# A change to a kernel

A Trainium2 kernel in raw Bass. Each change is traced through the code before it is run; then its result is given, and at the end why.

## The inputs

From the reference program:

~~~python
D_MODEL = 2048
BATCH = 1
SEQ = 512
DEPTH = 1
DEC_BATCH = 1
DEC_SEQ = 32
PAST_LEN = 512
CHUNK = 64
CONV_DIM = D_MODEL // 2
CONV_WIDTH = 31
GLA_HEADS = 4
GLA_DK = D_MODEL // 16
GLA_DV = D_MODEL // 8
GLA_RANK = 16
GLA_TAU = 16.0
QK_DIM = GLA_HEADS * GLA_DK
V_DIM = GLA_HEADS * GLA_DV
IN_COLS = 2 * CONV_DIM + 2 * QK_DIM + 2 * V_DIM + GLA_RANK
PEER_HEADS = 8
PEER_NKEYS = 128
PEER_TOPK = 16
PEER_DKEY = 256
PEER_BLOCK = 128
N_EXPERTS = PEER_NKEYS * PEER_NKEYS
LN_EPS = 1e-5
ALPHA = (2.0 * DEPTH) ** 0.25
BETA = (8.0 * DEPTH) ** -0.25
kernel_name = 'hymba_conformer_gla_peer_stream'
_drawn_inputs = setup_inputs
def setup_inputs(seed: int = 0) -> dict:
    key = jax.random.key(seed)
    ks = jax.random.split(key, 24)
    nrm = lambda i, shape, s: jax.random.normal(ks[i], shape, jnp.float32) * s
    dsc = D_MODEL ** -0.5
    w_in = jnp.concatenate([
        nrm(0, (DEPTH, D_MODEL, CONV_DIM), dsc * BETA),
        nrm(1, (DEPTH, D_MODEL, CONV_DIM), dsc),
        nrm(2, (DEPTH, D_MODEL, 2 * QK_DIM), dsc),
        nrm(3, (DEPTH, D_MODEL, V_DIM), dsc * BETA),
        nrm(4, (DEPTH, D_MODEL, V_DIM + GLA_RANK), dsc),
    ], axis=-1)
    return {
        'x_prompt': nrm(5, (BATCH, SEQ, D_MODEL), 1.0),
        'x_sample': nrm(6, (DEC_BATCH, DEC_SEQ, D_MODEL), 1.0),
        'state_conv': nrm(7, (DEPTH, DEC_BATCH, CONV_WIDTH - 1, CONV_DIM), 0.5),
        'state_gla': nrm(8, (DEPTH, DEC_BATCH, GLA_HEADS, GLA_DK, GLA_DV), 0.5),
        'w_in': w_in,
        'conv_w': nrm(9, (DEPTH, CONV_WIDTH, CONV_DIM), CONV_WIDTH ** -0.5),
        'conv_b': nrm(10, (DEPTH, CONV_DIM), 0.02),
        'conv_ln_g': 1.0 + nrm(11, (DEPTH, CONV_DIM), 0.02),
        'conv_ln_b': nrm(12, (DEPTH, CONV_DIM), 0.02),
        'gla_gate_w': nrm(13, (DEPTH, GLA_RANK, QK_DIM), GLA_RANK ** -0.5),
        'gla_gate_b': 1.0 + nrm(14, (DEPTH, QK_DIM), 0.1),
        'gla_norm_g': 1.0 + nrm(15, (DEPTH, V_DIM), 0.02),
        'w_out': nrm(16, (DEPTH, D_MODEL, D_MODEL), dsc * BETA),
        'ln1_g': 1.0 + nrm(17, (DEPTH, D_MODEL), 0.02),
        'ln1_b': nrm(18, (DEPTH, D_MODEL), 0.02),
        'peer_w_query': nrm(19, (DEPTH, D_MODEL, PEER_HEADS * PEER_DKEY), dsc),
        'peer_sub_keys': nrm(20, (DEPTH, PEER_HEADS, 2, PEER_NKEYS, PEER_DKEY // 2), (PEER_DKEY // 2) ** -0.5),
        'peer_u': nrm(21, (DEPTH, N_EXPERTS, D_MODEL), dsc),
        'peer_v': nrm(22, (DEPTH, N_EXPERTS, D_MODEL), BETA),
        'ln2_g': 1.0 + nrm(23, (DEPTH, D_MODEL), 0.02),
        'ln2_b': jax.random.normal(jax.random.fold_in(key, 99), (DEPTH, D_MODEL), jnp.float32) * 0.02,
    }
def setup_inputs(seed=0):
    import zlib
    import numpy as np
    out = dict(_drawn_inputs(seed))
    spreads = {}
    factors = {'conv_ln_g': 3.089,
     'conv_ln_b': 3.152,
     'gla_norm_g': 3.164,
     'ln2_g': 2.882,
     'ln2_b': 2.846}
    for name, (base, spread) in spreads.items():
        noise = np.random.default_rng([zlib.crc32(name.encode()), seed]).standard_normal(out[name].shape)
        drawn = base * np.exp(spread * noise) if base else spread * noise
        out[name] = __import__('jax').numpy.asarray(drawn.astype(out[name].dtype))
    for name, factor in factors.items():
        out[name] = (out[name] * factor).astype(out[name].dtype)
    return out
~~~

## The kernel

This version passes the check below. Parts that the changes do not touch are left out, as marked.

~~~python
from contextlib import ExitStack
import numpy as np
import concourse.bass as bass
from concourse import mybir
from concourse.alu_op_type import AluOpType as ALU
F32 = mybir.dt.float32
F32R = mybir.dt.float32r
BF16 = mybir.dt.bfloat16
U32 = mybir.dt.uint32
I32 = mybir.dt.int32
ACT = mybir.ActivationFunctionType
AX = mybir.AxisListType.X
P = 128
# ... lines 14 to 19 stand in the diff
CT = CONV // P
NPAD = CW - 1
EXT = NPAD + TP + NPAD + TS
YL = EXT - NPAD
HEADS, DK, DV, RANK = 4, 128, 256, 16
TAU = 16.0
CH = 64
NC = TP // CH
PH, NKEY, TOPK = 8, 128, 16
TT = 5
# ... lines 30 to 37 left out
XSLOTS = SLOTS // NB
ALL = SLOTS + XSLOTS
HB = 32
EPS = 1e-5
# ... lines 42 to 64 left out
class Counts:
    def __init__(self, eng):
        self.eng, self.base, self.loops = eng, {}, []
    def value(self, sem):
        v = self.base.get(sem.name, 0)
# ... lines 70 to 73 left out
    def inc(self, ins, sem):
        ins.then_inc(sem, 1)
        self.base[sem.name] = self.base.get(sem.name, 0) + 1
    def done(self, ins, sem):
        self.inc(ins, sem)
        self.eng.wait_ge(sem, self.value(sem))
    def lag(self, ins, sem):
        self.inc(ins, sem)
        v = self.value(sem)
# ... lines 83 to 86 left out
class _Loop:
    def __init__(self, c, n, per):
        self.c, self.n, self.per = c, n, {s.name: k for s, k in per.items()}
    def __enter__(self):
        self.fori = self.c.eng.Fori(0, self.n)
        reg = self.fori.__enter__()
        self.before = dict(self.c.base)
        self.c.loops.append((reg, self.per))
        return reg
    def __exit__(self, *e):
        self.c.loops.pop()
        if e[0] is None:
            for name in set(self.c.base) | set(self.per):
                got = self.c.base.get(name, 0) - self.before.get(name, 0)
                assert got == self.per.get(name, 0), (name, got, self.per.get(name, 0))
                self.c.base[name] = self.before.get(name, 0) + self.n * got
        return self.fori.__exit__(*e)
def program(nc, xT, w_in, w_f, w_out, w_q, u_t, v_t, conv_state, conv_w, conv_vec, gla_state,
# ... lines 105 to 107 left out
    with ctx:
# ... lines 109 to 111 left out
        def sem(name):
            return ctx.enter_context(nc.semaphore(name))
        ROW = T * 4
# ... lines 115 to 129 left out
        ident = at("ident", [P, P], F32, C0)
        ones = at("ones", [P, P], F32, C0 + 512)
        iota = at("iota", [P, P], F32, C0 + 1024)
        cvec = at("cvec", [P, 3, CT], F32, C0 + 1536)
        gb = at("gb", [P, HEADS], F32, C0 + 1632)
        ng = at("ng", [P, HEADS * 2], F32, C0 + 1664)
# ... lines 136 to 146 left out
        gw = at("gw", [RANK, HEADS, P], F32, S0 + 1792)
# ... lines 148 to 169 left out
        sum1 = at("sum1", [P, T], F32, S0 + 9344)
        sum2 = at("sum2", [P, T], F32, S0 + 11520)
        sq = at("sq", [P, T], F32, S0 + 13696)
        tmp = [at(f"tmp{u}", [P, T], F32, S0 + 15872 + u * ROW) for u in range(2)]
        NX = 8
        x2t = [at(f"x2t{u}", [P, T], F32, S0 + u * ROW) for u in range(NX)]
        SC = 4
# ... lines 177 to 179 left out
        sc = at("sc", [P, SC, TT, P], F32, o); o += SC * TT * P * 4
# ... lines 181 to 195 left out
        g_col = [at(f"g_col{i}", [P, TT, P], dt, S0 + 7840 + i * TT * P * 4) for i, dt in enumerate((F32, F32, U32))]
# ... lines 197 to 217 left out
        gath = [at(f"gath{v}", [P, D], F32, G0 + v * D * 4) for v in range(3)]
        y_x = at("y_x", [P, D], F32, G0 + 3 * D * 4)
        HG = G0 + 4 * D * 4
        assert M0 + 4 * ROW <= HG and HG + EG * ROWD <= M0 + 4 * ROW + 2 * HK * TH * 4
        y_sp = at("y_sp", [P, D], F32, HG + EG * ROWD)
        assert HG + EG * ROWD + D * 4 <= M1
# ... lines 224 to 228 left out
        fsum1 = at("fsum1", [P, T], F32, M0)
        fsum2 = at("fsum2", [P, T], F32, M0 + ROW)
        fsq = [at(f"fsq{u}", [P, T], F32, M0 + (2 + u) * ROW) for u in range(2)]
        XT = HK * TH * 4
        t1h, t1l, t2h = [at(n, [P, HK, TH], F32R, M0 + 4 * ROW + j * XT) for j, n in enumerate(("t1h", "t1l", "t2h"))]
        t2l, t4h, t4l = [at(n, [P, HK, TH], F32R, M1 + j * XT) for j, n in enumerate(("t2l", "t4h", "t4l"))]
# ... lines 235 to 237 left out
        ps = ctx.enter_context(nc.psum_tensor("ps", [P, 8, 512], F32))
# ... lines 239 to 245 left out
        dve, act = sem("dve_step"), sem("act_step")
# ... lines 247 to 263 left out
        r_s, rsq_s, rsq_u, rst_s, rmean_mm, x2n_s, x2a_s, x2h_s, x2_s, sc_set = (
# ... lines 265 to 267 left out
        inv_s, root_s = sem("inverse_variance"), sem("inverse_deviation")
# ... lines 269 to 273 left out
        h_st = [sem("h_stored0"), sem("h_stored1")]
        g_in = [sem(f"g_pair{q}_in") for q in range(EG // 2)]
        h_in = [sem(f"h_pair{q}_in") for q in range(EG // 2)]
        h_out, w_s, y_add = sem("gelu_out"), sem("w_ready"), sem("y_added")
        xt_s, xt_hi, xt_lo = sem("x_sum"), sem("x_sum_hi"), sem("x_sum_lo")
        op_sum, op_hi, op_lo, prod = sem("operand_sum"), sem("operand_hi"), sem("operand_lo"), sem("product_done")
        part_s, blk_sum, blk_h = sem("partial_moved"), sem("block_summed"), sem("block_gelu")
        pair_in = [sem(f"pair_slot{b}_in") for b in range(3)]
# ... lines 282 to 287 stand in the diff
        POOL_K = range(2, KT, 3)
        ids_s, rows_in, dlo, slot_s, y_sp_s, y_turn, y_sp_u = (
            sem("slot_ids"), sem("v_rows_laid"), sem("w_lo_split_dve"), sem("slot_added"),
            sem("slots_done"), sem("slots_turned"), sem("turned_used"))
        sh_in = [sem(f"slot_h_in{b}") for b in range(ALL // HB)]
        sv_in = [sem(f"slot_v_in{b}") for b in range(3)]
        G_TILES = range(SPARSE)
        PUTS = len(G_TILES) * TOPK
# ... lines 296 to 298 left out
        v_rows = nc.dram_tensor("v_rows", (NKEY * P, D), F32, kind="Internal").ap()
# ... lines 300 to 306 left out
        NZ, NCV, NO, NQ = 6 * HEADS, 2 * CT, KT, 2 * PH
        A_OUT, A_Q, A_U = NZ + NCV, NZ + NCV + NO, NZ + NCV + NO + NQ
        BLK = 10
        assert BLK * HEADS == A_OUT and 2 * HEADS == CT
        A_V = A_U + KU
        D0 = A_V
        halves = [slice(h * TH, (h + 1) * TH) for h in range(2)]
        e_state, e_sample = NPAD + TP, NPAD + TP + NPAD
        LAST = HEADS - 1
        def n_conv(c):
            return A_OUT - 4 if c == CT - 1 else BLK * (c // 2) + 2 * (c % 2)
        def n_head(h, j):
            return BLK * h + 4 + j - (2 if h == LAST and j < 4 else 0)
        chunks = [(c, c * CH, CH) for c in range(NC)] + [(NC, TP, TS)]
        def parts(a):
            return a.rearrange("p (h t) -> p h t", h=2)
        def zr(u):
# ... lines 324 to 329 stand in the diff
        TURN = 2
        def f(ap):
            return ap.bitcast(F32)
        def raw(t, half):
            w = (wraw[:, 1], wraw[:, 0], wraw2[:])[t % 3]
            return w[:, half * HK:(half + 1) * HK]
        def op_part(w, q):
            return w[:, q // 2, (q % 2) * HK:(q % 2 + 1) * HK]
        def x_part(a, c, h):
            return a[:, c * HK:(c + 1) * HK, halves[h]]
# ... lines 340 to 346 left out
        def hblk(i, r, h):
            return hb[:, i % 2, r, halves[h]]
        block = ctx.enter_context(nc.Block())
        @block.sync
        def _(sp):
# ... lines 352 to 363 left out
            for dst, src in ((ident, ident_in), (iota, iota_in), (cvec, conv_vec), (gb, gate_b), (ng, norm_g),
# ... lines 365 to 374 left out
            for i, p in enumerate((i_last + 2, i_last + 3, i_last + 1, i_last + 4)):
# ... lines 376 to 395 left out
            def v_rows_in(g, m):
                for d in range(2):
                    to = v_dst[g, m, d] if isinstance(g, int) else v_dst[bass.ds(g, 1), m, d].rearrange("o j e c -> (o j) e c")
                    fr = v_src[g, m, d] if isinstance(g, int) else v_src[bass.ds(g, 1), m, d].rearrange("o j e c -> (o j) e c")
                    load(to, fr, rows_in)
# ... lines 401 to 482 left out
        def _(pool):
            nc.gpsimd.memset(ones[:], 1.0).then_inc(ones_set, 1)
            def lo(n, u, freed):
# ... lines 486 to 488 left out
                for k in range(0, KT, 4):
                    part = slice(k, k + 4)
                    ins = nc.gpsimd.tensor_tensor(wl[:, u, part], wraw[:, u, part], f(wh[:, u, part]), ALU.subtract)
# ... lines 492 to 499 left out
            for c in range(CT):
                pool.wait_ge(mixh_s, c + 3)
                nc.gpsimd.tensor_tensor(ml[:, c], yf[:, c], f(mh[:, c]), ALU.subtract).then_inc(mixc_s, 1)
            lo_pairs(A_OUT // 2 + 1, A_Q // 2)
            lo(A_Q, 0, A_Q - 1)
            pool.wait_ge(rst_s, 1)
            lo(A_Q + 1, 1, A_Q)
            for k in range(KT):
                pool.wait_ge(x2h_s, k + 1)
                nc.gpsimd.tensor_tensor(xl[:, k], x2t[k % NX][:], f(xh[:, k]), ALU.subtract).then_inc(x2_s, 1)
# ... lines 510 to 524 left out
            for b in range(NB):
                to, fr = slice(b * TS, (b + 1) * TS), slice(b * XSLOTS, (b + 1) * XSLOTS)
                for dst, src in ((x_ids, r_ids), (x_hid, r_hid), (x_gate, r_gate)):
                    nc.gpsimd.dma_start(dst[to], src[:, fr]).then_inc(pk_s, 16)
# ... lines 529 to 552 left out
            pool.wait_ge(root_s, HEADS + 4)
            for i, k in enumerate(POOL_K):
                nc.gpsimd.tensor_tensor(acc[:, k], acc[:, k], fsum1[:], ALU.subtract).then_inc(n2_pool, 1)
                pool.wait_ge(n2_pool, 2 * i + 1)
                nc.gpsimd.tensor_tensor(acc[:, k], acc[:, k], fsum2[:], ALU.mult).then_inc(n2_pool, 1)
        @block.tensor
        def _(pe):
            mat = nc.tensor.matmul
            def job(u, n, ah, al, out, waits, first_k=None, ks=range(KT), begin=True, end=True, split=None):
# ... lines 562 to 566 left out
                for k in ks:
                    if first_k:
                        first_k(k)
                    for w, m in ((wh, ah), (wh, al), (wl, ah)):
                        for h in range(2):
                            ins = mat(out[:, h], w[:, u, k], m[:, k, halves[h]],
# ... lines 573 to 577 left out
            for k in range(KT):
                if k % 4 == 0:
                    pe.wait_ge(x_in[k // 4], 16)
                for h in range(2):
                    ins = mat(ps[0:RANK, 4 + h, 0:TH], wf_raw[:, k], x_raw[:, k, halves[h]],
                              start=(k == 0), stop=(k == KT - 1))
            ins.then_inc(f_mm, 1)
            def mean_mm(s1, s2, b, wait, value, done):
                pe.wait_ge(wait, value)
                for j, s in enumerate((s1, s2)):
# ... lines 588 to 593 stand in the diff
                if c % 2:
                    return [(sg_s if gate else glu_s, c)]
                return [(z_out, 3 * c if gate else 3 * c - 1)] if c else []
            def conv_piece(h, i):
                c, gate, q = 2 * h + 2 + i // 8, i // 4 % 2, i % 4
                if h == LAST:
                    if i < 8:
                        head_job(h, 4 + i // 4, ks=range(4 * q, 4 * q + 4), begin=(q == 0), end=(q == 3))
# ... lines 602 to 605 left out
                job(gate, n_conv(c) + gate, xh, xl, zr(gate), conv_waits(c, gate),
                    ks=range(4 * q, 4 * q + 4), begin=(q == 0), end=(q == 3))
            def head_job(h, j, **part):
# ... lines 609 to 612 left out
                job(j % 2, n_head(h, j), xh, xl, zr(j % 2), w, **part)
            def vg_pieces(h, i):
                j, q = 2 + i // 2, i % 2
                if h == LAST and j >= 4:
                    c, gate = CT - 1, j - 4
                    job(gate, n_conv(c) + gate, xh, xl, zr(gate), conv_waits(c, gate),
# ... lines 619 to 621 left out
            def gates(h):
                pe.wait_ge(f_out, 1)
                pe.wait_ge(consts_in, 16 * 9)
                if h:
                    pe.wait_ge(inv_s, h)
                for i in range(2):
                    ins = mat(ps[:, 4 + i, 0:TH], gw[:, h], flr[:, halves[i]], start=True, stop=True)
                ins.then_inc(gz_mm, 1)
            def gla(h):
# ... lines 631 to 634 left out
                for l in range(7):
# ... lines 636 to 644 left out
                    for c, t0, n in chunks:
# ... lines 646 to 648 left out
                        ins = mat(ps[0:n, bank, col:col + n], a[:, t0:t0 + n], m[:, t0:t0 + n],
# ... lines 650 to 654 left out
                for c in range(NC):
                    for v in range(2):
                        col = (c % 2) * DV + v * P
                        ins = nc.tensor.transpose(ps[0:CH, 4 + c // 2, col:col + P],
                                                  z[:, 2 + v, c * CH:(c + 1) * CH], ident[:])
# ... lines 660 to 662 left out
                for v in range(2):
                    ins = nc.tensor.transpose(ps[0:TS, 4, v * P:v * P + P], z[:, 2 + v, TP:T], ident[:])
# ... lines 665 to 668 left out
                for c, t0, n in chunks:
                    ins = nc.tensor.transpose(ps[0:n, 4 + c // 4, (c % 4) * P:(c % 4) * P + P],
                                              ke[0][:, t0:t0 + n], ident[:])
# ... lines 672 to 674 left out
                for c in range(NC):
                    ins = mat(ps[:, 4 + c // 2, (c % 2) * DV:(c % 2 + 1) * DV], kdN[:, c], vN[:, c],
# ... lines 677 to 680 left out
                mat(ps[:, 4, 0:DV], kdN[0:TS, NC], vN[0:TS, NC], start=True, stop=True).then_inc(p_mm, 1)
# ... lines 682 to 686 left out
                def o_scores(v):
                    for c, t0, n in chunks:
                        mat(o_ps(v, c, t0, n), vN[0:n, c, v * P:(v + 1) * P], scT[0:n, c, 0:n],
                            start=(c == 0 or (c == NC and v == 0)), stop=False)
                def o_states(v):
                    for c, t0, n in chunks[1:]:
                        ins = mat(o_ps(v, c, t0, n), state[:, c % NC, v * P:(v + 1) * P], qe[1][:, t0:t0 + n],
# ... lines 694 to 704 left out
                for i in range(2):
                    for v in range(2):
                        ins = mat(ps[:, 4 + i, 0:TH], ones[:], ke[v][:, halves[i]], start=(v == 0), stop=(v == 1))
                ins.then_inc(rs_mm, 1)
                if h == LAST:
                    pe.wait_ge(z_out, NZ)
                    mean_mm(csum1, csum2, 0, cst_s, 1, cmean_mm)
# ... lines 712 to 717 left out
            for c in range(2):
                for gate in range(2):
                    job(gate, n_conv(c) + gate, xh, xl, zr(gate), conv_waits(c, gate))
            for h in range(HEADS):
# ... lines 722 to 729 left out
            for u in range(2):
                job(u, A_OUT + u, mh, ml, zr(u), [(stat_s, 1)], w_out_k, ks=range(CT, KT), end=False)
            for k in range(CT - 4):
                for u in range(2):
                    job(u, A_OUT + u, mh, ml, zr(u), [], w_out_k, ks=range(k, k + 1), begin=False, end=False)
            for u in range(2):
                job(u, A_OUT + u, mh, ml, zr(u), [], w_out_k, ks=range(CT - 4, CT), begin=False)
# ... lines 737 to 743 stand in the diff
                job(u, n + A_Q, xh, xl, zr(u), [(q_out, n - 1)])
            def key_scores(u, n):
                pe.wait_ge(q_out, n + 1)
                if not (isinstance(n, int) and n < 2):
                    pe.wait_ge(s_out, n - 1)
                for tt, (t0, m) in enumerate(TOPK_TILES):
                    o_ps = ps[0:m, 4 + 2 * u, tt * P:tt * P + P] if tt < 4 else ps[0:m, 5 + 2 * u, 0:P]
                    key = skT[:, n] if isinstance(n, int) else skT[:, bass.ds(n, 1)].rearrange("p o c -> p (o c)")
                    ins = mat(o_ps, qT[:, u, t0:t0 + m], key, start=True, stop=True)
                ins.then_inc(s_mm, 1)
            for k in range(KT - 6):
                for u in range(2):
                    job(u, A_Q + u, xh, xl, zr(u), [(r_s, NO)], x2_k, ks=range(k, k + 1), begin=(k == 0), end=False)
            for u in range(2):
                job(u, A_Q + u, xh, xl, zr(u), [], x2_k, ks=range(KT - 6, KT), begin=False)
# ... lines 759 to 767 left out
            with pe.Fori(0, KU // 4) as i:
                for w in range(4):
                    n = i * 4 + w
                    job(w % 2, n + A_U, xh, xl, zr(w % 2), [(h_out, n + 1)])
            def product(kind, ready, waits, bh, bl, q):
# ... lines 773 to 776 left out
                for k in range(HK):
                    for w, m in ((ah, bh), (ah, bl), (al, bh)):
                        ins = mat(bank(kind), w[:, k], m[:, k], start=(k == 0 and w is ah and m is bh),
                                  stop=(k == HK - 1 and w is al))
                ins.then_inc(prod, 1)
            def pair(i, first=False):
                n = [n_op(kind, 0) + 1 if first else i * 7 + j for j, kind in enumerate((1, 2, 4, 5, 6, 3, 7))]
# ... lines 784 to 802 left out
            def v_products(v, u, d, e, out, begin, end):
                for w, m in ((wh, Wh[v]), (wh, Wl[v]), (wl, Wh[v])):
                    ins = mat(out, w[:, u, d * EG + e], m[:, e],
# ... lines 806 to 846 left out
            for m in range(EG):
                v_tile(NG - 2, 0, m // 2, m % 2)
                if m < 4:
                    if m:
                        pe.wait_ge(y_sp_u, m)
                    for j in range(4):
                        k = 4 * m + j
                        ins = nc.tensor.transpose(ps[:, TURN, j * P:(j + 1) * P], y_sp[:, k * P:(k + 1) * P], ident[:])
                    ins.then_inc(y_turn, 1)
            pe.wait_ge(y_sp_u, 4)
            pe.wait_ge(y_sp_s, 2)
            for k in range(KT):
# ... lines 859 to 865 stand in the diff
            go = nc.scalar.activation
            def hi(n, u, freed):
                a.wait_ge(w_in_s[u], n * 8 + (16 - 8 * u))
                if freed is not None:
                    a.wait_ge(mm, freed)
                go(wh[:, u], wraw[:, u], ACT.Copy).then_inc(whi, 1)
            a.sem_inc(h_out, 2)
            for i in range(4):
                a.wait_ge(x_in[i], 16)
                go(xh[:, 4 * i:4 * i + 4], x_raw[:, 4 * i:4 * i + 4], ACT.Copy).then_inc(x_hi, 1)
            hi(0, 0, None)
            hi(1, 1, None)
            a.wait_ge(f_mm, 1)
            go(parts(flr[:]), ps[0:RANK, 4:6, 0:TH], ACT.Copy).then_inc(f_out, 1)
            a.wait_ge(consts_in, 16 * 9)
# ... lines 881 to 889 stand in the diff
            a.wait_ge(x_lo, 4)
            a.dma_start(cst[:], conv_state).then_inc(cst_in, 16)
            def conv_value(c):
                n = n_conv(c)
                a.wait_ge(mm, n + 1)
                hi(n + 2, 0, None)
            def conv_gate(c):
                n, e = n_conv(c) + 1, c % 2
# ... lines 898 to 913 left out
            def evict(h, j):
# ... lines 915 to 920 left out
                go(parts(z[:, j]), zr(j % 2), ACT.Silu if j >= 4 else ACT.Copy,
                   scale=DK ** -0.5 if j == 0 else 1.0).then_inc(z_out, 1)
                hi(n + 2, j % 2, n + 1)
            def decay(h, l):
                a.wait_ge(dist_s, 7 * h + l + 1)
                n = TP if l == 0 else T
                go(dist[l % 2][:, 0:n], dist[l % 2][:, 0:n], ACT.Exp, scale=1.0 / TAU).then_inc(decay_s, 1)
            def gla(h):
                nxt = 2 * h + 2 if h + 1 < HEADS else None
# ... lines 930 to 934 left out
                C.done(go(parts(qe[0][:]), yr(0), ACT.Abs, bias=gb[:, h:h + 1]), gz_ra)
                C.done(go(qe[0][:], qe[0][:], ACT.Exp, scale=-1.0), act)
# ... lines 937 to 949 left out
                go(qe[0][:], bcum[:], ACT.Exp, scale=1.0 / TAU).then_inc(decay_s, 1)
# ... lines 951 to 955 left out
                go(dist[0][:], dist[0][:], ACT.Exp, scale=1.0 / TAU).then_inc(decay_s, 1)
# ... lines 957 to 961 left out
                go(vN[:, 0:NC].rearrange("p (b c) v -> p b (c v)", c=2), ps[0:CH, 4:8, :], ACT.Copy).then_inc(vt_out, 1)
                a.wait_ge(vt_mm, 2 * h + 2)
                go(vN[0:TS, NC], ps[0:TS, 4, 0:DV], ACT.Copy).then_inc(vt_out, 1)
                a.wait_ge(kt_mm, h + 1)
                go(kdN[:, 0:NC].rearrange("p (b c) v -> p b (c v)", c=4), ps[0:CH, 4:6, :], ACT.Copy)
                go(kdN[0:TS, NC], ps[0:TS, 6, 0:P], ACT.Copy).then_inc(kt_out, 1)
# ... lines 968 to 979 left out
                if h + 1 < HEADS:
                    gla_state_in(h + 1)
                for v in range(2):
                    go(z[:, 2 + v, 0:TP], ps[:, 4 + v, :], ACT.Copy)
                    go(ke[v][:, 0:TP], ps[:, 4 + v, :], ACT.Square)
                go(z[:, 2:4, TP:T], ps[:, 6, 0:2 * TS].rearrange("p (v t) -> p v t", v=2), ACT.Copy)
# ... lines 986 to 988 left out
                if not nxt:
# ... lines 990 to 994 left out
                    a.wait_ge(st_out, 32 * HEADS)
                    for i in range(2):
                        r = slice(i * CT // 2, (i + 1) * CT // 2)
# ... lines 998 to 1004 left out
            for h in range(HEADS):
                gla(h)
            a.wait_ge(head_out, HEADS)
# ... lines 1008 to 1010 left out
            for i in range(2):
                if i:
                    root(sum2, HEADS)
                go(mh[:, CT + 4 * i:CT + 4 * i + 4], hf[:, 4 * i:4 * i + 4], ACT.Copy).then_inc(mixh_s, 1)
            for c in range(CT + 1):
                if c < CT:
                    a.wait_ge(ycn_s, c + 1)
                    go(yf[:, c], yf[:, c], ACT.Silu, scale=cvec[:, 1, c:c + 1],
                       bias=cvec[:, 2, c:c + 1]).then_inc(ysilu_s, 1)
                if c:
                    a.wait_ge(ysilu_s, c)
                    go(mh[:, c - 1], yf[:, c - 1], ACT.Copy).then_inc(mixh_s, 1)
            with C.loop(NO // 2, {}) as i:
                for u in range(2):
                    n = i * 2 + u
                    a.wait_ge(mm, n + (A_OUT + 1))
                    hi(n + (A_OUT + 2), u, None)
                    a.wait_ge(r_s, n + 1)
                    a.wait_ge(rsq_u, n + 1)
                    go(sq[:], r1[:, bass.ds(n, 1)].rearrange("p o t -> p (o t)"), ACT.Square).then_inc(rsq_s, 1)
                    a.wait_ge(zero_set, 1)
# ... lines 1032 to 1038 stand in the diff
                    go(x2t[k % NX][:], x2t[k % NX][:], ACT.Identity, scale=lvec[:, 0, k:k + 1],
                       bias=lvec[:, 1, k:k + 1]).then_inc(x2a_s, 1)
                if k:
                    a.wait_ge(x2a_s, k)
                    go(xh[:, k - 1], x2t[(k - 1) % NX][:], ACT.Copy).then_inc(x2h_s, 1)
            a.wait_ge(sc_set, 1)
            def q_evict(u, n, hi_next):
                a.wait_ge(mm, n + (A_Q + 1))
                if not (isinstance(n, int) and n < 2):
                    a.wait_ge(s_mm, n - 1)
                go(parts(qT[:, u]), zr(u), ACT.Copy).then_inc(q_out, 1)
                if hi_next:
                    hi(n + (A_Q + 2), u, None)
            def score_evict(n, slot, first=False):
# ... lines 1053 to 1055 left out
                go(sc[:, slot, 0:4].rearrange("p q k -> p (q k)"), ps[:, 4 + 2 * (slot % 2), :], ACT.Copy)
                go(sc[0:TS, slot, 4], ps[0:TS, 5 + 2 * (slot % 2), 0:P], ACT.Copy).then_inc(s_out, 1)
# ... lines 1058 to 1069 left out
            def u_tile(n, w, first):
# ... lines 1071 to 1073 left out
                C.done(go(parts(hb[:, w // 2, w % 2]), zr(w % 2), ACT.Gelu), h_out)
# ... lines 1075 to 1078 left out
            def x_sum_hi(to, n):
                a.wait_ge(xt_s, n)
                go(to, xt_raw[:], ACT.Copy).then_inc(xt_hi, 1)
            def op_round(kind, i):
# ... lines 1083 to 1092 left out
                go(op_part(wh, q), op_src(kind, i), ACT.Copy).then_inc(op_hi, 1)
# ... lines 1094 to 1097 left out
            C.base[h_out.name] = 2
# ... lines 1099 to 1121 left out
            for i in range(NP):
# ... lines 1123 to 1125 left out
                go(hblk(i, 0, 0), bank(1), ACT.Copy).then_inc(part_s, 1)
# ... lines 1127 to 1138 left out
            for e in range(EG):
                a.wait_ge(wp_s, e + 1)
                go(Wh[0][:, e], wt[e % 2][:], ACT.Copy).then_inc(wh_s, 1)
# ... lines 1142 to 1145 left out
            def w_round(g, v, es):
                for e in es:
                    a.wait_ge(wp_s, g * EG + (EG + e + 1))
                    go(Wh[v][:, e], wt[e % 2][:], ACT.Copy).then_inc(wh_s, 1)
# ... lines 1150 to 1156 left out
                    v_rounds(i * 2 + v, 1 - v)
            v_rounds(NG - 2, 1)
            for m in range(EG):
                n = (NG - 1) * EG + m
                if m + 2 < EG:
                    hi(A_V + n + 2, m % 2, A_V + 2 * n + 2)
                for k in (2 * m, 2 * m + 1):
                    a.wait_ge(y_add, AHEAD + (NG - 1) * KT + k + 1)
# ... lines 1165 to 1172 stand in the diff
                else:
                    a.wait_ge(n2_dve, k + 1 - len([j for j in POOL_K if j < k]))
                go(acc[:, k], acc[:, k], ACT.Identity, scale=lvec[:, 2, k:k + 1],
                   bias=lvec[:, 3, k:k + 1]).then_inc(n2_out, 1)
            a.wait_ge(y_st, 16 * (KT // 2))
            a.wait_ge(st_out, 32 * HEADS)
            a.wait_ge(cst_out, 32)
            a.wait_ge(g_zero, 16 * 2 * NG)
# ... lines 1181 to 1183 left out
        def _(v_):
            C = Counts(v_)
            tt_, ts_, stt_, cp = (nc.vector.tensor_tensor, nc.vector.tensor_scalar,
# ... lines 1187 to 1190 left out
            C.base[y_add.name] = AHEAD
            v_.sem_inc(rsq_u, 1)
            C.base[rsq_u.name] = 1
            for i in range(4):
                s = slice(4 * i, 4 * i + 4)
                v_.wait_ge(x_hi, i + 1)
                C.inc(tt_(xl[:, s], x_raw[:, s], f(xh[:, s]), ALU.subtract), x_lo)
# ... lines 1198 to 1208 left out
            def gla(h):
# ... lines 1210 to 1214 left out
                C.done(ts_(parts(bcum[:]), yr(0), gb[:, h:h + 1], 0.0, ALU.add, ALU.min), gz_rd)
# ... lines 1216 to 1220 left out
                C.done(tt_(ke[0][:], bcum[:], qe[0][:], ALU.subtract), dve)
                C.done(nc.vector.tensor_tensor_scan(bcum[:], keep[:], ke[0][:], 0.0, ALU.mult, ALU.add), dve)
                def distances(l):
                    b, n, m = blocks(bcum, l)
                    d, _, _ = blocks(dist[l % 2], l)
                    mid = b[:, :, 0, m - 1:m].to_broadcast([P, n, m])
                    tt_(d[:, :, 0], mid, b[:, :, 0], ALU.subtract)
                    C.done(tt_(d[:, :, 1], b[:, :, 1], mid, ALU.subtract), dist_s)
                def take_scores(l):
                    v_.wait_ge(sc_mm, 7 * h + l + 1)
                    b = 4 + 2 * (l % 2)
                    m8 = masks[:, l:l + 1].to_broadcast([CH, NC, CH])
# ... lines 1233 to 1258 left out
                tt_(dist[0][:, 0:TP].rearrange("p (c t) -> p c t", c=NC),
                    end[:, :, CH - 1:CH].to_broadcast([P, NC, CH]), end, ALU.subtract)
                C.done(tt_(dist[0][:, TP:T], bcum[:, T - 1:T].to_broadcast([P, TS]), bcum[:, TP:T], ALU.subtract),
# ... lines 1262 to 1282 left out
                for c in range(1, NC):
                    e = c * CH + CH - 1
                    C.done(stt_(state[:, c + 1], state[:, c], qe[0][:, e:e + 1],
# ... lines 1286 to 1289 left out
                C.done(stt_(s_new[:], state[:, 0], qe[0][:, T - 1:T], ps[:, 4, 0:DV], ALU.mult, ALU.add), p_out)
                conv_add_square(c1)
                if h == HEADS - 1:
# ... lines 1293 to 1299 left out
                C.done(ts_(parts(qe[0][:]), yr(0), 1.0 / DV, EPS, ALU.mult, ALU.add), dve)
                C.done(nc.vector.reciprocal(qe[0][:], qe[0][:]), inv_s)
                if h == LAST:
                    v_.wait_ge(cmean_mm, 1)
                    variance(CONV, sum1, sum2, sq, zr)
                    v_.sem_inc(stat_s, 1)
                v_.wait_ge(root_s, C.base[inv_s.name])
                for v in range(2):
                    C.done(stt_(z[:, 2 + v], z[:, 2 + v], ng[:, 2 * h + v:2 * h + v + 1], qe[0][:],
                                ALU.mult, ALU.mult), dve)
                v_.wait_ge(z_out, 6 * h + 6)
                for v in range(2):
                    j = 2 * h + v
                    to = hf[:, j] if h == HEADS - 1 else z[:, 2 + v]
                    C.done(tt_(to, z[:, 2 + v], z[:, 4 + v], ALU.mult), head_out if v else dve)
            def glu(c):
# ... lines 1316 to 1318 left out
                for r, src in ((slice(NPAD, NPAD + TH), ps[:, 0, 0:TH]),
                               (slice(NPAD + TH, e_state), ps[:, 1, 0:TP - TH])):
                    tt_(ext[:, e, r], src, ext[:, e, r], ALU.mult)
                r = slice(e_sample, EXT)
# ... lines 1323 to 1328 left out
            def conv_taps(c, w0, w1):
                for w in range(w0, w1):
                    y_, rows, tap = yb[w % 2], ext[:, c % 2, w:w + YL], cwt[:, c, w:w + 1]
                    if w == 0:
                        ins = ts_(y_[:], rows, tap, cvec[:, 0, c:c + 1], ALU.mult, ALU.add)
                    elif w == 1:
                        ins = ts_(y_[:], rows, tap, None, ALU.mult)
                    else:
                        ins = stt_(y_[:], rows, tap, y_[:], ALU.mult, ALU.add)
                    C.lag(ins, tap_s)
            def conv_end(c):
# ... lines 1340 to 1342 left out
                v_.wait_ge(tap_s, C.value(tap_s))
                tt_(yfb[:, e, 0:TP], yb[0][:, 0:TP], yb[1][:, 0:TP], ALU.add)
                C.done(tt_(yfb[:, e, TP:T], yb[0][:, e_state:YL], yb[1][:, e_state:YL], ALU.add), yf_s)
                C.done(tt_(csum1[:], csum1[:], yfb[:, e], ALU.add), dve)
            def conv_add_square(c):
                v_.wait_ge(csq_s, c + 1)
                C.done(tt_(csum2[:], csum2[:], csq[:], ALU.add), csq_u)
            def variance(n, s1, s2, t, sums):
                C.done(ts_(parts(s1[:]), sums(0), 1.0 / n, None, ALU.mult), dve)
# ... lines 1352 to 1361 stand in the diff
            nc.vector.memset(csum1[:], 0.0)
            C.done(nc.vector.memset(csum2[:], 0.0), dve)
            glu(0)
            for h in range(HEADS):
                if h < LAST:
                    conv_rows(2 * h)
                    conv_taps(2 * h, 0, CW // 2)
                    glu(2 * h + 1)
# ... lines 1370 to 1372 left out
            C.done(nc.vector.reciprocal(sum2[:], sum2[:]), inv_s)
            def mix_lo(i):
                r = slice(CT + 4 * i, CT + 4 * i + 4)
                v_.wait_ge(mixh_s, i + 1)
                C.inc(tt_(ml[:, r], hf[:, 4 * i:4 * i + 4], f(mh[:, r]), ALU.subtract), mix_s)
            mix_lo(0)
            v_.wait_ge(root_s, C.base[inv_s.name])
            mix_lo(1)
            for c in range(0, CT, 2):
                v_.wait_ge(yf_in[c // (CT // 2)], 16)
                for d in range(2):
                    C.lag(tt_(yf[:, c + d], yf[:, c + d], sum1[:], ALU.subtract), dve)
                v_.wait_ge(dve, C.value(dve))
                for d in range(2):
                    C.inc(tt_(yf[:, c + d], yf[:, c + d], sum2[:], ALU.mult), ycn_s)
# ... lines 1388 to 1390 left out
            nc.vector.memset(sum1[:], 0.0)
            C.done(nc.vector.memset(sum2[:], 0.0), dve)
            with C.loop(NO // 2, {dve: 4, r_s: 2, rsq_u: 2}) as i:
                for u in range(2):
                    n = bass.ds(i * 2 + u, 1)
                    v_.wait_ge(mm, i * 2 + (A_OUT + u + 1))
                    C.done(stt_(parts(one(r1[:, n])), parts(one(f(xh[:, n]))), ALPHA, zr(u), ALU.mult, ALU.add), dve)
                    C.done(stt_(one(r1[:, n]), one(f(xl[:, n])), ALPHA, one(r1[:, n]), ALU.mult, ALU.add), r_s)
                    C.done(tt_(sum1[:], sum1[:], one(r1[:, n]), ALU.add), dve)
# ... lines 1400 to 1408 stand in the diff
                    if k >= NX:
                        v_.wait_ge(x2_s, k - NX + 1)
                        v_.wait_ge(x2_st[k % NX], 16)
                    C.inc(stt_(parts(x2t[k % NX][:]), yr(0), -1.0 / D, parts(r1[:, k]), ALU.mult, ALU.add), dve)
# ... lines 1413 to 1418 stand in the diff
                    ins = nc.vector.max(best[:, tt, 0:8], vals[:, tt])
                C.done(ins, dve)
                for tt in range(TT):
                    nc.vector.max_index(num[:, tt, 0:8], best[:, tt, 0:8], vals[:, tt])
                    ins = nc.vector.match_replace(work[:, tt], best[:, tt, 0:8], vals[:, tt], LOWEST)
                C.done(ins, used)
                for tt in range(TT):
                    ins = nc.vector.max(best[:, tt, 8:16], work[:, tt])
# ... lines 1427 to 1432 left out
            for h in range(PH):
                for p in range(2):
                    v_.wait_ge(s_out, 2 * h + p + 1)
                    top16(sc[:, (2 * h + p) % SC], scw, sv[:, p], si[:, p], topk_s)
                C.done(cp(sif[:], si[:]), dve)
                s4 = [P, TT, 16, 16]
                C.done(tt_(cand[:].rearrange("p t (a b) -> p t a b", a=16),
                           sv[:, 0].unsqueeze(3).to_broadcast(s4), sv[:, 1].unsqueeze(2).to_broadcast(s4), ALU.add), dve)
                top16(cand, candw, bs, pos, dve)
                cp(picks[:, 0, :, h], bs[:])
                ts_(pab[:, 0], pos[:], 4, None, ALU.logical_shift_right)
                C.done(ts_(pab[:, 1], pos[:], 15, None, ALU.bitwise_and), dve)
# ... lines 1445 to 1447 left out
                for p in range(2):
                    at_ = pabf[:, p].rearrange("p t k -> p (t k)").unsqueeze(2).to_broadcast(flat)
                    C.done(tt_(oh3, at_, iota[:, 0:16].unsqueeze(1).to_broadcast(flat), ALU.is_equal), dve)
                    C.done(tt_(oh[:], oh[:], sif[:, p].unsqueeze(2).to_broadcast(s4), ALU.mult), dve)
# ... lines 1452 to 1454 left out
            gs_b = gsum[:].unsqueeze(2).to_broadcast([P, TT * PH, 16])
            C.done(tt_(g2, g2, gs_b, ALU.subtract), gd_s)
            v_.wait_ge(x2_s, KT)
            def x_sum(first, then, n):
                C.done(tt_(xt_raw[:], *first, ALU.subtract), dve)
                for j, (b, op) in enumerate(then):
# ... lines 1461 to 1464 left out
            def x_sum_lo(to, hi, n):
                v_.wait_ge(xt_hi, n)
                C.done(tt_(to, xt_raw[:], f(hi), ALU.subtract), xt_lo)
            def xb(a, c, h):
                return f(x_part(a, c, h))
            x_sum((xb(xh, 0, 1), xb(xh, 0, 0)), ((xb(xl, 0, 1), ALU.add), (xb(xl, 0, 0), ALU.subtract)), 1)
# ... lines 1471 to 1475 left out
            x_sum((xb(xh, 1, 1), xb(xh, 0, 1)), ((xb(xl, 1, 1), ALU.add), (xb(xl, 0, 1), ALU.subtract)), 4)
            v_.wait_ge(ge_s, 1)
            C.done(nc.vector.tensor_reduce(gsum[:], g2, AX, ALU.add), dve)
            C.done(nc.vector.reciprocal(gsum[:], gsum[:]), dve)
# ... lines 1480 to 1482 left out
            C.done(tt_(s_h[:], ident[:], iota[:], ALU.mult), dve)
            C.done(nc.vector.tensor_reduce(s_tok[:], s_h[:], AX, ALU.add), dve)
            cp(s_gate[:], sparse(0))
            C.done(stt_(s_w[:], sparse(1), float(P), sparse(2), ALU.mult, ALU.add), dve)
            cp(s_ids[:], s_w[:])
            C.done(ts_(s_h[:], s_w[:], float(SD), s_tok[:], ALU.mult, ALU.add), dve)
            C.done(ts_(s_h[:], s_h[:], float(TS), None, ALU.add), dve)
# ... lines 1490 to 1492 left out
            C.done(stt_(r_f[:], rest(1), float(P), rest(2), ALU.mult, ALU.add), dve)
            cp(r_ids[:], r_f[:])
            C.done(ts_(r_f[:], r_f[:], float(SD), s_tok[0:TS], ALU.mult, ALU.add), dve)
            C.done(cp(r_hid[:], r_f[:]), dve)
            C.done(tt_(fold[:], ident[:, 0:TS], ident[:, TS:2 * TS], ALU.add), dve)
            for b in range(2, NB):
                ins = tt_(fold[:], fold[:], ident[:, b * TS:(b + 1) * TS], ALU.add)
# ... lines 1500 to 1503 left out
            C.done(ts_(g_idx[:], g_idx[:], EG - 1, None, ALU.bitwise_and), dve)
            C.done(cp(g_col[0][:], g_idx[:]), dve)
            C.done(ts_(g_col[0][:], g_col[0][:], float(TD - P * TD), None, ALU.mult), dve)
            C.done(stt_(g_col[1][:], flat(1), float(P * TD), g_col[0][:], ALU.mult, ALU.add), dve)
            C.done(stt_(g_col[0][:], flat(2), float(EG * TD), g_col[1][:], ALU.mult, ALU.add), dve)
            for tt in G_TILES:
                ins = ts_(g_col[1][:, tt], g_col[0][:, tt], s_tok[:], float(TOPK_TILES[tt][0]), ALU.add, ALU.add)
# ... lines 1511 to 1514 left out
            def op_low(kind, i, n):
                v_.wait_ge(op_hi, n + 1)
                q = op_slot(kind, i)
                C.inc(tt_(op_part(wl, q), op_src(kind, i), f(op_part(wh, q)), ALU.subtract), op_lo)
# ... lines 1519 to 1524 left out
            def sum2_of(i):
                C.inc(tt_(op_temp, op_temp, raw(2 * i, 0), ALU.subtract), op_sum)
            def sum4_of(i):
                C.inc(tt_(raw(2 * i, 1), raw(2 * i, 1), op_temp, ALU.subtract), op_sum)
            def sum3_of(i):
                C.inc(tt_(raw(2 * i + 1, 0), raw(2 * i, 0), raw(2 * i + 1, 0), ALU.subtract), op_sum)
            def block(kind, i, to, src):
# ... lines 1532 to 1534 left out
                C.done(tt_(hblk(i, *to), hblk(i, *src), bank(kind), ALU.add), blk_sum)
# ... lines 1536 to 1566 left out
            def v_lo_first(n):
                v_.wait_ge(whi, A_V + n + 1)
                C.inc(tt_(wl[:, n], wraw[:, n], f(wh[:, n]), ALU.subtract), dlo)
# ... lines 1570 to 1575 left out
            def w_lows(g, v, es):
                for e in es:
                    v_.wait_ge(wh_s, g * EG + e + 1)
                    C.inc(tt_(Wl[v][:, e], wt[e % 2][:], f(Wh[v][:, e]), ALU.subtract), w_s)
            def add_y(n, d):
                if n < (NG - 1) * EG and 2 * (n % EG) + d in KEEP:
                    v_.sem_inc(y_add, 1)
                    C.base[y_add.name] += 1
# ... lines 1584 to 1587 left out
                if k in KEEP:
                    C.done(stt_(a_, a_, ALPHA, ps[:, KEEP[k], 0:TD], ALU.mult, ALU.add), y_add)
                elif n < EG:
                    v_.wait_ge(acc_in[k // 4], 16)
                    C.done(stt_(a_, a_, ALPHA, yd(n % 2, d), ALU.mult, ALU.add), y_add)
                else:
                    C.done(tt_(a_, a_, yd(n % 2, d), ALU.add), y_add)
            def v_lo_split(n):
                v_.wait_ge(whi, A_V + n + 1)
                v_.wait_ge(mm, A_V + 2 * n - 2)
                C.inc(tt_(wl[:, n % 2], wraw[:, n % 2], f(wh[:, n % 2]), ALU.subtract), dlo)
            def slot(s):
                if s % HB == 0:
                    v_.wait_ge(sh_in[s // HB], 16 * HB)
                    if s < SLOTS:
                        b = slice(s, s + HB)
# ... lines 1604 to 1608 left out
                if s in (0, SLOTS):
                    C.inc(ts_(y[:], gath[s % 3][:], w, None, ALU.mult), slot_s)
                else:
                    v_.wait_ge(slot_s, s)
                    C.inc(stt_(y[:], gath[s % 3][:], w, y[:], ALU.mult, ALU.add), slot_s)
            def w_lo(e):
                v_.wait_ge(wh_s, e + 1)
                C.inc(tt_(Wl[0][:, e], wt[e % 2][:], f(Wh[0][:, e]), ALU.subtract), w_s)
# ... lines 1617 to 1636 left out
            for n in range((NG - 1) * EG):
# ... lines 1638 to 1641 left out
                if n > (NG - 2) * EG and m <= 4:
                    v_.wait_ge(y_turn, m)
                    a_ = acc[:, 4 * m - 4:4 * m, T - P:T]
                    C.inc(stt_(a_, a_, ALPHA, ps[:, TURN].rearrange("p (k t) -> p k t", k=4), ALU.mult, ALU.add),
# ... lines 1646 to 1662 left out
            C.done(stt_(a_, a_, ALPHA, ps[:, TURN].rearrange("p (k t) -> p k t", k=KT), ALU.mult, ALU.add), dve)
            nc.vector.memset(fsum1[:], 0.0)
            C.done(nc.vector.memset(fsum2[:], 0.0), dve)
            for k in range(KT):
                add_y((NG - 1) * EG + k // 2, k % 2)
                if k % 2 and k < KT - 4:
                    v_lo_split((NG - 1) * EG + k // 2 + 2)
                C.done(tt_(fsum1[:], fsum1[:], acc[:, k], ALU.add), dve)
                v_.wait_ge(n2_sq, k + 1)
# ... lines 1672 to 1678 stand in the diff
                    C.done(stt_(a_, yr(0), -1.0 / D, a_, ALU.mult, ALU.add), dve)
                    C.inc(tt_(a_, a_, yr(1), ALU.mult), n2_dve)
def _tiles(w, cols):
    n = w.shape[1] // cols
    return np.ascontiguousarray(w.reshape(-1, P, n, cols).transpose(2, 1, 0, 3))
def _by_feature(a):
    return np.ascontiguousarray(a.T.reshape(-1, P, a.shape[0]).transpose(1, 0, 2))
# ... lines 1686 to 1689 left out
def kernel(x_prompt, x_sample, state_conv, state_gla, w_in, conv_w, conv_b, conv_ln_g, conv_ln_b,
# ... lines 1691 to 1695 left out
    QK, V = HEADS * DK, HEADS * DV
    o = np.cumsum([0, CONV, CONV, QK, QK, V, V])
    part = {n: _tiles(w_in[:, o[i]:o[i + 1]], P) for i, n in enumerate(["val", "gate", "q", "k", "v", "g"])}
    order = []
    for h in range(HEADS):
# ... lines 1701 to 1707 left out
    ins = {
# ... lines 1709 to 1719 left out
        "gate_w": np.ascontiguousarray(np.asarray(gla_gate_w)[0].reshape(RANK, HEADS, P)),
# ... lines 1721 to 1725 left out
        "ident": np.eye(P, dtype=np.float32),
# ... lines 1727 to 1729 left out
    outs = {"y": (P, KT, T), "conv_p": (P, CT, NPAD), "conv_s": (P, CT, NPAD),
            "gla_p": (P, HEADS, DV), "gla_s": (P, HEADS, DV)}
# ... lines 1732 to 1740 left out
    y = np.asarray(r["out_y"]).transpose(2, 1, 0).reshape(T, D)
# ... lines 1742 to 1747 left out
~~~

## The check

Each version is built for the chip and then run in the instruction-level simulator with its race detector on. The run must end, and the outputs must be finite and agree with the reference within bounds. A version can fail by a data race, a semaphore race, a deadlock, NaN or inf, wrong values, a read of memory that it has not written, or a refusal by the build. The simulator fills memory that was never written with NaN and refuses most reads of bytes that still belong to an earlier tile. The race detector takes semaphore waits and drains, with what follows from them, as order. Queue order serves between TensorE's matmuls and transposes, except in the row-tile case below; on another engine it does not order a compute instruction's write after an earlier compute instruction's read, whatever the distance. It also counts as data races, when nothing orders them, two engines on one PSUM bank and 32-partition quadrant, reads included; two matmuls from different row tiles of one tiling mode into one bank and quadrant; and two Pool instructions in which different Q7 cores both read or both write the same 16 partitions, the cores being counted from each operand's start partition. A wait on an engine's compute instruction covers its earlier compute instructions. Most reads of SBUF or PSUM bytes last written under another tensor's name are refused, padding included.

## Change 1, to the kernel above

~~~diff
--- before.py
+++ after.py
@@ -14,6 +14,7 @@
 TP, TS = 512, 32
 T = TP + TS
 TH = T // 2
+TQ = T // 4
 D = 2048
 KT = D // P
 CONV, CW = 1024, 31
@@ -282,6 +283,7 @@
         x2_st = [sem(f"x2_stored{u}") for u in range(NX)]
         acc_in = [sem(f"acc_in{j}") for j in range(4)]
         wp_s, wh_s = sem("w_product"), sem("w_hi")
+        q_spread = sem("deviation_spread")
         n2_sq, n2_used, n2_st, n2_mm, n2_dve, n2_pool, n2_out, y_st = (
             sem("norm2_square"), sem("norm2_square_used"), sem("norm2_sums"), sem("norm2_mean_mm"),
             sem("norm2_by_dve"), sem("norm2_by_pool"), sem("norm2_out"), sem("y_stored"))
@@ -324,6 +326,9 @@
             return ps[:, 2 * u:2 * u + 2, 0:TH]
         def yr(u):
             return ps[:, 4 + 2 * u:6 + 2 * u, 0:TH]
+        QB = 6
+        def quarter(q):
+            return slice(q * TQ, (q + 1) * TQ)
         def yd(u, d):
             return ps[:, 4 + 2 * u + d, 0:TD]
         KEEP = {0: 0, 1: 1, 2: 3}
@@ -588,6 +593,22 @@
                     for i in range(2):
                         ins = mat(ps[:, b + 2 * j + i, 0:TH], ones[:], s[:, halves[i]], start=True, stop=True)
                 ins.then_inc(done, 1)
+            def norm_mm(s1, s2, wait, value, done):
+                pe.wait_ge(wait, value)
+                for j, s in enumerate((s1, s2)):
+                    for q in range(4):
+                        ins = mat(ps[32 * q:32 * q + 32, QB, j * TQ:(j + 1) * TQ], ones[:, 0:32], s[:, quarter(q)],
+                                  start=True, stop=True)
+                ins.then_inc(done, 1)
+                for i in range(2):
+                    ins = mat(yr(0)[:, i], ones[:], s1[:, halves[i]], start=True, stop=True)
+                ins.then_inc(done, 1)
+            def spread(dev, n):
+                pe.wait_ge(root_s, n)
+                for q in range(4):
+                    ins = mat(yr(1)[:, q // 2, q % 2 * TQ:(q % 2 + 1) * TQ],
+                              ident[:, 32 * q:32 * q + 1].to_broadcast([P, P]), dev, start=True, stop=True)
+                ins.then_inc(q_spread, 1)
             def conv_waits(c, gate):
                 if c == CT - 1:
                     return [(z_out, 6 * LAST + 3 + gate)]
@@ -737,7 +758,8 @@
             with pe.Fori(1, NO // 2) as i:
                 for u in range(2):
                     job(u, i * 2 + (A_OUT + u), mh, ml, zr(u), [(r_s, i * 2 + (u - 1))])
-            mean_mm(sum1, sum2, 4, rst_s, 1, rmean_mm)
+            norm_mm(sum1, sum2, rst_s, 1, rmean_mm)
+            spread(tmp[1][:, 0:TQ], HEADS + 2)
             def x2_k(k):
                 pe.wait_ge(x2_s, k + 1)
             def q_job(u, n):
@@ -859,7 +881,8 @@
                 ins = mat(ps[:, TURN, k * TS:(k + 1) * TS], y_x[:, k * P:(k + 1) * P], fold[:], start=True, stop=True)
             ins.then_inc(y_turn, 1)
             v_group(NG - 1, 1)
-            mean_mm(fsum1, fsum2, 4, n2_st, 1, n2_mm)
+            norm_mm(fsum1, fsum2, n2_st, 1, n2_mm)
+            spread(fsq[1][:, 0:TQ], HEADS + 3)
         @block.scalar
         def _(a):
             C = Counts(a)
@@ -881,9 +904,9 @@
             def root(buf, n):
                 a.wait_ge(inv_s, n + 1)
                 go(buf[:], buf[:], ACT.Sqrt).then_inc(root_s, 1)
-            def root_to_psum(buf, n):
+            def root_quarters(buf, n):
                 a.wait_ge(inv_s, n + 1)
-                go(yr(1), parts(buf[:]), ACT.Sqrt).then_inc(root_s, 1)
+                go(buf[:, 0:TQ], buf[:, 0:TQ], ACT.Sqrt).then_inc(root_s, 1)
             def gla_state_in(h):
                 a.dma_start(state[:, 0], gla_state[:, h]).then_inc(gs_in, 16)
             gla_state_in(0)
@@ -1032,7 +1055,7 @@
                     g = g_rows[bass.ds(n, 1)].rearrange("o j e t -> (o j) e t")
                     for e in (0, 4):
                         a.dma_start(g[:, e:e + 4], zeros[:]).then_inc(g_zero, 16)
-            root_to_psum(sum2, HEADS + 1)
+            root_quarters(tmp[1], HEADS + 1)
             for k in range(KT + 1):
                 if k < KT:
                     a.wait_ge(x2n_s, k + 1)
@@ -1165,8 +1188,11 @@
                     if k >= 2:
                         a.wait_ge(n2_used, k - 1)
                     go(fsq[k % 2][:], acc[:, k], ACT.Square).then_inc(n2_sq, 1)
-            root_to_psum(fsum2, HEADS + 2)
-            go(fsum2[:], fsum2[:], ACT.Sqrt).then_inc(root_s, 1)
+            a.wait_ge(n2_mm, 2)
+            go(parts(fsum1[:]), yr(0), ACT.Copy, scale=1.0 / D)
+            root_quarters(fsq[1], HEADS + 2)
+            a.wait_ge(q_spread, 2)
+            go(parts(fsum2[:]), yr(1), ACT.Copy).then_inc(root_s, 1)
             for k in range(KT):
                 if k in POOL_K:
                     a.wait_ge(n2_pool, 2 * POOL_K.index(k) + 2)
@@ -1352,10 +1378,15 @@
                 C.done(tt_(t[:], s1[:], s1[:], ALU.mult), dve)
                 C.done(stt_(parts(s2[:]), sums(1), 1.0 / n, parts(t[:]), ALU.mult, ALU.subtract), dve)
                 C.done(ts_(s2[:], s2[:], 0.0, EPS, ALU.max, ALU.add), dve)
-            def norm_stats(n, s1, s2, t, sums):
-                variance(n, s1, s2, t, sums)
-                C.done(nc.vector.reciprocal(s2[:], s2[:]), inv_s)
-                v_.wait_ge(root_s, C.base[inv_s.name])
+            def norm_stats(n, t, dev, mean, spreads):
+                m, v, d = t[:, 0:TQ], t[:, TQ:2 * TQ], dev[:, 0:TQ]
+                C.done(ts_(m, ps[:, QB, 0:TQ], 1.0 / n, None, ALU.mult), dve)
+                C.done(tt_(v, m, m, ALU.mult), dve)
+                C.done(stt_(d, ps[:, QB, TQ:2 * TQ], 1.0 / n, v, ALU.mult, ALU.subtract), dve)
+                C.done(ts_(d, d, 0.0, EPS, ALU.max, ALU.add), dve)
+                C.done(nc.vector.reciprocal(d, d), inv_s)
+                v_.wait_ge(mean, 2)
+                v_.wait_ge(q_spread, spreads)
             v_.wait_ge(cst_in, 16)
             for e in range(2):
                 nc.vector.memset(ext[:, e, 0:NPAD], 0.0)
@@ -1400,9 +1431,8 @@
                     v_.wait_ge(rsq_s, i * 2 + (u + 1))
                     C.done(tt_(sum2[:], sum2[:], sq[:], ALU.add), rsq_u)
             v_.sem_inc(rst_s, 1)
-            C.done(nc.vector.memset(sc[:], 0.0), sc_set)
             v_.wait_ge(rmean_mm, 1)
-            norm_stats(D, sum1, sum2, tmp[0], yr)
+            norm_stats(D, tmp[0], tmp[1], rmean_mm, 1)
             v_.wait_ge(g_zero, 16 * 2 * NG)
             for k0 in range(0, KT, 2):
                 for k in (k0, k0 + 1):
@@ -1413,6 +1443,7 @@
                 for k in (k0, k0 + 1):
                     v_.wait_ge(dve, C.value(dve) - (k == k0))
                     C.inc(tt_(parts(x2t[k % NX][:]), parts(x2t[k % NX][:]), yr(1), ALU.mult), x2n_s)
+            C.done(nc.vector.memset(sc[:], 0.0), sc_set)
             LOWEST = -3.0e38
             def top16(vals, work, best, num, used):
                 for tt in range(TT):
@@ -1672,7 +1703,7 @@
                 C.done(tt_(fsum2[:], fsum2[:], fsq[k % 2][:], ALU.add), n2_used)
             v_.sem_inc(n2_st, 1)
             v_.wait_ge(n2_mm, 1)
-            norm_stats(D, fsum1, fsum2, fsq[0], yr)
+            norm_stats(D, fsq[0], fsq[1], n2_mm, 2)
             for k in range(KT):
                 if k not in POOL_K:
                     a_ = parts(acc[:, k])
~~~

### Trace

**Step 1. The diff, hunk by hunk.**
- `TQ = T // 4` = 136.
- New semaphore `q_spread`.
- `QB = 6` and `quarter(q)`, a 136-column slice. `yr(0)` is banks 4 and 5, `yr(1)` is banks 6 and 7, so `QB` is the first bank of `yr(1)`.
- New TensorE helpers: `norm_mm` (bank 6 columns 0:272, then banks 4 and 5, two increments) and `spread` (banks 6 and 7, one increment of `q_spread`).
- Norm 1 and norm 2 on TensorE call both helpers instead of `mean_mm(..., 4, ...)`.
- `root_to_psum` becomes `root_quarters`, a Sqrt in place on `buf[:, 0:TQ]`.
- The ACT tail of norm 2 copies `yr(0)` into `fsum1`, takes the root of `fsq[1]`, then copies `yr(1)` into `fsum2`.
- `norm_stats` works on bank 6, a scratch `t` and a `dev` buffer, and waits on `mean` and `q_spread`.
- The `sc` memset moves behind the x2 loop.

**Step 2. The quarter sums in `norm_mm`.** For q = 0 and 3, `ps[32 * q:32 * q + 32, QB, j * TQ:(j + 1) * TQ]` names partitions 0:32 and 96:128, columns 0:136 for `s1` and 136:272 for `s2`. The stationary operand is `ones[:, 0:32]`, the moving one `s[:, quarter(q)]`, 128 x 136. The Trainium skill's TensorE page takes the column tile from the output's start partition at 0/32/64/96, and these four fit. Does the second `start=True` in a quadrant harm the first sum? It clears written bits, not data, and nothing accumulates later. All eight matmuls have the full 128 rows, so no two row tiles meet in a bank. Partition 32q+i thus holds the sums of token quarter q.

**Step 3. The values in `spread`.** The stationary operand is column 32q of `ident` repeated 128 times, so out[m, t] = dev[32q, t]. For q = 3 this lands in `yr(1)[:, 1, 136:272]`, tokens 408:544. The layout is token order. Every partition of `dev` is written by `norm_stats`, so zero weights meet finite numbers only. The step-0 stationary pattern steps partitions through dim 0 as usual and repeats only in the free dimension. The Trainium skill does not forbid it.

**Step 4. The counts of `root_s`.** Four heads give `HEADS`, `root(sum2, HEADS)` gives HEADS+1, and `root_quarters(tmp[1], HEADS + 1)` gives HEADS+2, which `spread(tmp[1][:, 0:TQ], HEADS + 2)` awaits. In norm 2 `root_quarters(fsq[1], HEADS + 2)` gives HEADS+3, which the second `spread` awaits. The `fsum2` copy gives HEADS+4, and Pool waits for exactly that. `inv_s` gains one per norm through `C.done(nc.vector.reciprocal(d, d), inv_s)`, so ACT's waits for HEADS+2 and HEADS+3 are met.

**Step 5. Does anything wait in a circle?** Norm 1 runs: DVE `rst_s`, TensorE sums, `rmean_mm` 1, DVE reciprocal, ACT root, TensorE `spread`, DVE `q_spread` 1. TensorE's second part of `norm_mm` needs nothing more. Norm 2: ACT waits for `n2_mm` 2 before its root, and TensorE reaches 2 without ACT. The moved `sc_set` is awaited by ACT only after its loop over `range(KT + 1)`, and the printed x2 loop needs `x2_s`, `x2_st` and `g_zero`, none of which follows a later ACT instruction. No cycle shows.

**Step 6. Buffers in norm 1.** `tmp[1]` lies at S0+18048; `x2t` ends at S0+17408, so it does not touch `dev`. `x2t[7]` overlaps `tmp[0]`, whose DVE reads ended under `C.done`. `x2t[4]` and `x2t[5]` overlap `sum1`, which TensorE reads for `yr(0)`; `v_.wait_ge(mean, 2)` covers that read. The address of `sc` stands in left-out lines; if it overlaps `tmp[1]`, the later memset follows `q_spread` 1 and so TensorE's read. The place of `zeros` is also left out.

**Step 7. PSUM in norm 1.** Does `spread` overwrite bank 6 under DVE's reads? DVE's last read of bank 6 is the `stt_` into `d`, closed by `C.done`, ahead of `inv_s`, ACT's root and `root_s`. While DVE reads bank 6, TensorE writes only banks 4 and 5. ACT reads no PSUM here. After `q_spread` 1, DVE alone reads banks 4 to 7 until `x2_s` lets the later jobs go on. Norm 1 is ordered.

**Step 8. Buffers in norm 2.** `fsq[0]` and `fsq[1]` were last written by ACT for k = 14 and 15; DVE waited for `n2_sq` and finished its reads under `n2_used`. ACT overwrites `fsum1` after `a.wait_ge(n2_mm, 2)`, which covers TensorE's reads of it, and `fsum2` still later. Pool's reads come after HEADS+4. These accesses are ordered.

**Step 9. ACT's first PSUM read in norm 2.** `go(parts(fsum1[:]), yr(0), ACT.Copy, scale=1.0 / D)` reads banks 4 and 5. DVE may be reading bank 6 then, a different bank. DVE later reads `yr(0)`. Is that ordered behind the copy? The copy precedes `root_quarters` on ACT, whose `root_s` increment releases `spread`, whose `q_spread` releases DVE. A wait on an engine's compute instruction covers its earlier compute instructions, so this pair closes.

**Step 10. ACT's second PSUM read.** The lines are `a.wait_ge(q_spread, 2)` and `go(parts(fsum2[:]), yr(1), ACT.Copy).then_inc(root_s, 1)`. This reads banks 6 and 7 on all 128 partitions, and its completion shows first in `root_s` = HEADS+4. On DVE the same `q_spread` 2 ends `norm_stats`. For k = 0, not in `POOL_K`, DVE runs `C.done(stt_(a_, yr(0), -1.0 / D, a_, ...), dve)` and then `C.inc(tt_(a_, a_, yr(1), ALU.mult), n2_dve)`, which reads banks 6 and 7.

What orders ACT's copy against that `tt_`? The removed `v_.wait_ge(root_s, C.base[inv_s.name])` would have given only HEADS+3, and it is gone. The one wait between the two is `C.done` on `dve`, DVE's own semaphore. In the other direction ACT waits for `n2_dve` only after the copy. So one event releases both engines, and both read banks 6 and 7 in all four quadrants with no edge between them. The earlier code had ACT take the second root from SBUF `fsum2`, so no such pair existed.

The Trainium skill's PSUM page states that a ScalarE read with a VectorE read on one bank and quadrant raises the collision, reads against reads included. The single `stt_` ahead of the `tt_` only shifts the times, and issue distance is no order.

**Step 11. Remaining places.** Pool touches SBUF only. The later `tt_` reads of `yr(1)`, k = 1 and on, stand in the same relation to the one ACT copy. No other engine uses banks 4 to 7 after `spread`.

**Step 12. Weighing.** Arithmetic, counts and progress hold on the printed lines. The one open pair is ACT's copy of `yr(1)` into `fsum2` against DVE's multiplies by `yr(1)` in norm 2, unordered on every schedule. A build refusal over the broadcast stationary operand is a smaller possibility. The forecast is a data race on PSUM banks 6 and 7.

Verdict before the run: it fails with a data race (chance of passing: 8 in 100).

### Result

The version failed with a data race.

~~~text
PsumBankConflict: PSUM bank conflict (core 0): DVE READ(ps) and the earlier Activation READ(ps) both use PSUM bank 6, partitions 0-31, and nothing orders them: the earlier instruction is Activation instruction #1346 and engine DVE is only synchronized with Activation instructions through #1345.
Prior Instruction I-14643 : ACT Activation wait:S[deviation_spread]>=2 out=[dt.float32@fsum2_160_set:[[544, 128], [1, 544]]] in=[dt.float32@ps_set+3072:[[4096, 128], [512, 2], [1, 272]], 0, 1, 0] func=ActivationFunctionType.Copy  update:S[inverse_deviation]++1
Current Instruction I-21735 : DVE TensorTensor wait:S[dve_step]>=383 out=[dt.float32@acc_154_set:[[8704, 128], [1, 544]]] in=[dt.float32@acc_154_set:[[8704, 128], [1, 544]], dt.float32@ps_set+3072:[[4096, 128], [512, 2], [1, 272]]] op=AluOpType.mult  update:S[norm2_by_dve]++1
~~~

## Trying a fix

Step 10 found this pair: Activation #1346 is the copy of `yr(1)` into `fsum2`, I-21735 the `tt_` counted by `n2_dve`. `q_spread` 2 carries DVE only through #1345, the root. DVE must wait for `root_s` = HEADS+4, which the copy raises as `inverse_deviation`.

~~~diff
--- before.py
+++ after.py
@@ -1705,4 +1705,5 @@
             v_.wait_ge(n2_mm, 1)
             norm_stats(D, fsq[0], fsq[1], n2_mm, 2)
+            v_.wait_ge(root_s, HEADS + 4)
             for k in range(KT):
                 if k not in POOL_K:
~~~

The wait puts ACT's copy before every DVE read of `yr(1)` in the last loop. ACT reaches HEADS+4 after `q_spread` 2 without needing `n2_dve`, so no circle arises; the count is the one Pool awaits. Norm 1 has no ACT read of PSUM and needs nothing. What remains is a fault in the last loop or in the output values, neither of which the stopped run reached; the spread arithmetic holds on the printed lines. Chance of passing: 91 in 100.

The patched version passed the check.

The run confirms the edge on `root_s` and shows no second fault under the check; the patched version was not run on a chip. The patch cures the fault. It gives up only the overlap of DVE's first `stt_` on `yr(0)` with the copy; the wait could stand just before the first `tt_`. The forecast's "neither of which the stopped run reached" is false for the last loop: the refused multiply stands in it.

## Why change 1 failed

The rule comes from the message and the PSUM page: two engines on one bank and quadrant conflict, reads included. Before the change, ACT's last access to `yr(1)` was the write in `root_to_psum`, which DVE's wait on `root_s` covered; the second root read and wrote SBUF only.

On the chip, the PSUM page measured ScalarE-read with VectorE-read raising `PSUM_COLLISION` with wrong data, so the hazard is real. Whether these two overlap in time was not run; the `stt_` in front may let the copy finish first, but nothing guarantees it.

The trace in hindsight. Step 10 decided it, and step 9's chain holds with it. Recounted: `tmp[1]` at S0+18048, the end of `x2t` at S0+17408, and the `root_s` and `inv_s` values.

The patched version keeps the broadcast stationary operand of steps 3 and 12 and passes, which settles the build doubt. It also keeps the quarter sums, the increments of `root_s` and `inv_s` and the moved `sc` memset. Step 6 left the places of `sc` and `zeros` to omitted lines, and step 4 took the per-head roots partly from omitted lines.

To carry over. When a change gives an engine a new PSUM access, reads included, check that something orders it against every other engine's access to the same bank and 32-partition quadrant, or that the two use different banks or different quadrants. Two accesses that one semaphore value releases are not ordered by it.
